# Start-up rework: x loaded in four parts, lambdas and tables moved, first weight unit split in halves, idle tensor-engine products, order of the first ffn sums

A Trainium2 kernel in raw Bass, reviewed for correctness before it was run.

## The reference

~~~python
import math
import jax, jax.numpy as jnp
from jax import lax
import numpy as np
D_MODEL = 1024
BATCH = 1
SEQ = 512
DEPTH = 2
HEAD_DIM = 64
N_DIFF = 4
DIFF_V = 2 * HEAD_DIM
N_FOX = 8
N_SB = 8
N_BRANCH = 3
D_FF = 2816
Q_BLOCK = 128
EPS = 1e-6
SUBLN_EPS = 1e-5
A_QK = N_DIFF * 2 * HEAD_DIM
W_A = N_DIFF * DIFF_V
W_B = N_FOX * HEAD_DIM
W_C = N_SB * HEAD_DIM
IN_SIZES = (A_QK, A_QK, W_A, W_B, W_B, W_B, N_FOX, W_C, W_C, W_C, N_BRANCH * D_MODEL)
N_IN = 9 * 512 + N_FOX + N_BRANCH * D_MODEL
kernel_name = "hybrid_diff_fox_stickbreak_macaron"
def _rmsnorm(x, g, eps=EPS):
    x32 = x.astype(jnp.float32)
    y = x32 * lax.rsqrt(jnp.mean(x32 * x32, axis=-1, keepdims=True) + eps)
    return (y * g.astype(jnp.float32)).astype(x.dtype)
def _swiglu(x, w1, w3, w2):
    return (jax.nn.silu(x @ w1) * (x @ w3)) @ w2
def _alibi_slopes(n_heads):
    return jnp.asarray([2.0 ** (-8.0 * (h + 1) / n_heads) for h in range(n_heads)], jnp.float32)
def _sweep(block_fn, seq):
    out = lax.map(block_fn, jnp.arange(seq // Q_BLOCK))
    nb, b, h, qb, e = out.shape
    return out.transpose(1, 0, 3, 2, 4).reshape(b, nb * qb, h * e)
def _diff_attention(q, k, v, lq1, lk1, lq2, lk2, subln_g, lam_init):
    b, s = q.shape[:2]
    q = q.reshape(b, s, N_DIFF, 2, HEAD_DIM)
    k = k.reshape(b, s, N_DIFF, 2, HEAD_DIM)
    v = v.reshape(b, s, N_DIFF, DIFF_V)
    f32 = jnp.float32
    lam = (jnp.exp(jnp.sum(lq1.astype(f32) * lk1.astype(f32)))
           - jnp.exp(jnp.sum(lq2.astype(f32) * lk2.astype(f32))) + lam_init)
    slopes = _alibi_slopes(N_DIFF)[:, None, None, None]
    scale = 1.0 / math.sqrt(HEAD_DIM)
    key_pos = jnp.arange(s)
    def block(i):
        qb = lax.dynamic_slice_in_dim(q, i * Q_BLOCK, Q_BLOCK, axis=1)
        dist = (i * Q_BLOCK + jnp.arange(Q_BLOCK))[:, None] - key_pos[None, :]
        logits = (jnp.einsum('bqhcd,bkhcd->bhcqk', qb, k).astype(f32) * scale
                  - slopes * dist.astype(f32))
        logits = jnp.where(dist >= 0, logits, -jnp.inf)
        p = jax.nn.softmax(logits, axis=-1)
        attn = p[:, :, 0] - lam * p[:, :, 1]
        return jnp.einsum('bhqk,bkhe->bhqe', attn.astype(v.dtype), v)
    o = _sweep(block, s).reshape(b, s, N_DIFF, DIFF_V)
    o = _rmsnorm(o, subln_g, SUBLN_EPS) * (1.0 - lam_init)
    return o.reshape(b, s, W_A)
def _forgetting_attention(q, k, v, f_logit, f_bias):
    b, s = q.shape[:2]
    q = q.reshape(b, s, N_FOX, HEAD_DIM)
    k = k.reshape(b, s, N_FOX, HEAD_DIM)
    v = v.reshape(b, s, N_FOX, HEAD_DIM)
    f32 = jnp.float32
    log_f = jax.nn.log_sigmoid(f_logit.astype(f32) + f_bias.astype(f32))
    c = jnp.cumsum(log_f, axis=1).transpose(0, 2, 1)
    scale = 1.0 / math.sqrt(HEAD_DIM)
    key_pos = jnp.arange(s)
    def block(i):
        qb = lax.dynamic_slice_in_dim(q, i * Q_BLOCK, Q_BLOCK, axis=1)
        cq = lax.dynamic_slice_in_dim(c, i * Q_BLOCK, Q_BLOCK, axis=2)
        dist = (i * Q_BLOCK + jnp.arange(Q_BLOCK))[:, None] - key_pos[None, :]
        logits = (jnp.einsum('bqhd,bkhd->bhqk', qb, k).astype(f32) * scale
                  + cq[..., :, None] - c[..., None, :])
        logits = jnp.where(dist >= 0, logits, -jnp.inf)
        p = jax.nn.softmax(logits, axis=-1)
        return jnp.einsum('bhqk,bkhe->bhqe', p.astype(v.dtype), v)
    return _sweep(block, s)
def _stick_breaking_attention(q, k, v):
    b, s = q.shape[:2]
    q = q.reshape(b, s, N_SB, HEAD_DIM)
    k = k.reshape(b, s, N_SB, HEAD_DIM)
    v = v.reshape(b, s, N_SB, HEAD_DIM)
    f32 = jnp.float32
    scale = 1.0 / math.sqrt(HEAD_DIM)
    key_pos = jnp.arange(s)
    def block(i):
        qb = lax.dynamic_slice_in_dim(q, i * Q_BLOCK, Q_BLOCK, axis=1)
        dist = (i * Q_BLOCK + jnp.arange(Q_BLOCK))[:, None] - key_pos[None, :]
        strict = dist > 0
        z = jnp.einsum('bqhd,bkhd->bhqk', qb, k).astype(f32) * scale
        log_keep = jnp.where(strict, jax.nn.log_sigmoid(-z), 0.0)
        later = lax.cumsum(log_keep, axis=3, reverse=True) - log_keep
        w = jnp.where(strict, jnp.exp(jax.nn.log_sigmoid(z) + later), 0.0)
        return jnp.einsum('bhqk,bkhe->bhqe', w.astype(v.dtype), v)
    return _sweep(block, s)
def setup_inputs(seed: int = 0) -> dict:
    key = jax.random.key(seed)
    ks = jax.random.split(key, 24)
    f32 = jnp.float32
    def nrm(k, shape, fan_in):
        return jax.random.normal(k, shape, f32) * fan_in ** -0.5
    def gain(k, shape):
        return 1.0 + 0.05 * jax.random.normal(k, shape, f32)
    return {
        "x": jax.random.normal(ks[0], (BATCH, SEQ, D_MODEL), f32),
        "ffn1_norm": gain(ks[1], (DEPTH, D_MODEL)),
        "ffn1_w1": nrm(ks[2], (DEPTH, D_MODEL, D_FF), D_MODEL),
        "ffn1_w3": nrm(ks[3], (DEPTH, D_MODEL, D_FF), D_MODEL),
        "ffn1_w2": nrm(ks[4], (DEPTH, D_FF, D_MODEL), D_FF),
        "mix_norm": gain(ks[5], (DEPTH, D_MODEL)),
        "w_in": nrm(ks[6], (DEPTH, D_MODEL, N_IN), D_MODEL),
        "forget_bias": jax.random.uniform(ks[7], (DEPTH, N_FOX), f32, 1.0, 4.0),
        "diff_lq1": 0.1 * jax.random.normal(ks[8], (DEPTH, HEAD_DIM), f32),
        "diff_lk1": 0.1 * jax.random.normal(ks[9], (DEPTH, HEAD_DIM), f32),
        "diff_lq2": 0.1 * jax.random.normal(ks[10], (DEPTH, HEAD_DIM), f32),
        "diff_lk2": 0.1 * jax.random.normal(ks[11], (DEPTH, HEAD_DIM), f32),
        "diff_subln": gain(ks[12], (DEPTH, DIFF_V)),
        "proj_a": nrm(ks[13], (DEPTH, W_A, D_MODEL), W_A),
        "proj_b": nrm(ks[14], (DEPTH, W_B, D_MODEL), W_B),
        "proj_c": nrm(ks[15], (DEPTH, W_C, D_MODEL), W_C),
        "w_out": nrm(ks[16], (DEPTH, D_MODEL, D_MODEL), D_MODEL),
        "ffn2_norm": gain(ks[17], (DEPTH, D_MODEL)),
        "ffn2_w1": nrm(ks[18], (DEPTH, D_MODEL, D_FF), D_MODEL),
        "ffn2_w3": nrm(ks[19], (DEPTH, D_MODEL, D_FF), D_MODEL),
        "ffn2_w2": nrm(ks[20], (DEPTH, D_FF, D_MODEL), D_FF),
        "final_norm": gain(ks[21], (D_MODEL,)),
    }
def reference(x, ffn1_norm, ffn1_w1, ffn1_w3, ffn1_w2, mix_norm, w_in, forget_bias,
              diff_lq1, diff_lk1, diff_lq2, diff_lk2, diff_subln, proj_a, proj_b, proj_c,
              w_out, ffn2_norm, ffn2_w1, ffn2_w3, ffn2_w2, final_norm):
    split_idx = np.cumsum(IN_SIZES)[:-1].tolist()
    h = x
    b, s, _ = x.shape
    for l in range(DEPTH):
        h = h + 0.5 * _swiglu(_rmsnorm(h, ffn1_norm[l]), ffn1_w1[l], ffn1_w3[l], ffn1_w2[l])
        u = _rmsnorm(h, mix_norm[l])
        z = u @ w_in[l]
        (a_q, a_k, a_v, b_q, b_k, b_v, b_f, c_q, c_k, c_v, g) = jnp.split(z, split_idx, axis=-1)
        lam_init = 0.8 - 0.6 * math.exp(-0.3 * l)
        o_a = _diff_attention(a_q, a_k, a_v, diff_lq1[l], diff_lk1[l], diff_lq2[l],
                              diff_lk2[l], diff_subln[l], lam_init)
        o_b = _forgetting_attention(b_q, b_k, b_v, b_f, forget_bias[l])
        o_c = _stick_breaking_attention(c_q, c_k, c_v)
        gates = jax.nn.sigmoid(g.reshape(b, s, N_BRANCH, D_MODEL))
        m = (gates[:, :, 0] * (o_a @ proj_a[l])
             + gates[:, :, 1] * (o_b @ proj_b[l])
             + gates[:, :, 2] * (o_c @ proj_c[l]))
        h = h + m @ w_out[l]
        h = h + 0.5 * _swiglu(_rmsnorm(h, ffn2_norm[l]), ffn2_w1[l], ffn2_w3[l], ffn2_w2[l])
    return _rmsnorm(h, final_norm)
_drawn_inputs = setup_inputs
def setup_inputs(seed=0):
    import zlib
    import numpy as np
    out = dict(_drawn_inputs(seed))
    spreads = {}
    factors = {'diff_lq1': 3.531, 'diff_lk2': 3.203}
    for name, (base, spread) in spreads.items():
        noise = np.random.default_rng([zlib.crc32(name.encode()), seed]).standard_normal(out[name].shape)
        drawn = base * np.exp(spread * noise) if base else spread * noise
        out[name] = __import__('jax').numpy.asarray(drawn.astype(out[name].dtype))
    for name, factor in factors.items():
        out[name] = (out[name] * factor).astype(out[name].dtype)
    return out
~~~

## The kernel before

This version passed the check below.

Parts that the change does not touch are left out, as marked.

~~~python
from contextlib import ExitStack, contextmanager
import math
import numpy as np
import concourse.bass as bass
from concourse import mybir
F32 = mybir.dt.float32
F32R = mybir.dt.float32r
BF16 = mybir.dt.bfloat16
F16 = mybir.dt.float16
ACT = mybir.ActivationFunctionType
ALU = mybir.AluOpType
AX_X = mybir.AxisListType.X
P = 128
D_MODEL, SEQ, DEPTH, D_FF = 1024, 512, 2, 2816
HEAD = 64
N_DIFF, N_FOX, N_SB = 4, 8, 8
EPS, SUBLN_EPS = 1e-6, 1e-5
ND = D_MODEL // P
NF = D_FF // P
NQ = SEQ // P
NT = 4
SCALE = 1.0 / math.sqrt(HEAD)
LN_EXP = "natural_log_exp_and_others"
NEG = -1.0e30
UNIT = 8
SLOTS = 3
QK_TILES = 18
RAWS = SLOTS + 1
UP_UNITS = 2 * NF
W2_UNITS = 3
DOWN_UNITS = W2_UNITS * ND
FFN_UNITS = UP_UNITS + DOWN_UNITS
HEAD_UNITS = 9
TAIL_UNITS = 9
MIXER_UNITS = HEAD_UNITS * NT + TAIL_UNITS * ND // 2 + ND
LAYER_UNITS = 2 * FFN_UNITS + MIXER_UNITS
N_UNITS = DEPTH * LAYER_UNITS
PLAIN = 3
HALF = SEQ // 2
PIECES = 7
assert UP_UNITS % RAWS == 0 and 2 * PLAIN % SLOTS == 0 and MIXER_UNITS % SLOTS == 2
Q_OFF = [P * i * (i + 1) // 2 for i in range(NQ)]
K_OFF = [P * (j * NQ - j * (j - 1) // 2) for j in range(NQ)]
TRI = P * NQ * (NQ + 1) // 2
PT_OFF = K_OFF[:-1] + [K_OFF[-1] + P]
PT_SIZE = TRI + P
WIDE = 2 * P
V_COLS = 3 * 2 * SEQ
GAINS = 3 * DEPTH + 1
P_GAIN = 0
P_SUBLN = P_GAIN + GAINS * ND
P_FB = P_SUBLN + DEPTH
P_WF = P_FB + DEPTH
P_END = P_WF + DEPTH * ND * N_FOX
C_IDENT, C_ONES, C_SEL = 0, P, 2 * P
C_MASK = C_SEL + N_FOX + N_DIFF
C_EPS = C_MASK + 4
C_END = C_EPS + 2
R_IDENT, R_CAUSAL, R_STRICT, R_NEGTRI, R_NEGONES, ROUNDED = 0, 1, 2, 3, 4, 5
IN_BF16 = R_NEGTRI
TAIL_ORDER = (1, 2, 0)
LATE = tuple(range(PLAIN, NF, 2))
LO_ORDER = (0, 1, *range(2, NF - 2, 2), *LATE[:5], NF - 2, *LATE[5:])
LANDINGS = tuple(1 + DEPTH * (2 * (UP_UNITS // RAWS + DOWN_UNITS // SLOTS) + (MIXER_UNITS + SLOTS - 1 - k) // SLOTS)
                 for k in range(SLOTS))
ALIBI_L, ALIBI_R = 4 * N_FOX, 5 * N_FOX
def lam_init(layer):
    return 0.8 - 0.6 * math.exp(-0.3 * layer)
class Counts:
    def __init__(self, eng, sems):
        self.eng = eng
        self.reg, self.more, self.base = {}, {}, {}
        for s in sems:
            self.reg[s] = eng.alloc_register(f"count_{len(self.reg)}_{eng.engine}".replace(".", "_"))
            eng.reg_mov(self.reg[s], 0)
            self.more[s], self.base[s] = 0, 0
# ... lines 77 to 104 left out
def trunk(nc, x, stream, params, lambdas, const, const_r, const_b, out):
    ctx = ExitStack()
    with ctx:
        def sb(name, cols, dt=F32):
            return ctx.enter_context(nc.sbuf_tensor(name, [P, cols], dt))
        def sb_two(name, cols):
            with nc.sbuf_tensor(name + "_whole", [P, cols], F32) as values:
                pass
            return values, sb(name, cols, F32R)
        O_HI, O_LO = 0, 3 * NT * SEQ
        QK = 2 * O_LO
        PT_HI = QK + QK_TILES * SEQ
        PT_LO = PT_HI + PT_SIZE
        AREA = PT_LO + PT_SIZE
        assert AREA >= NF * 2 * SEQ
        M_HI, M_LO = QK, QK + ND * SEQ
# ... lines 121 to 146 left out
        def g_lo(f):
            return area[:, f * 2 * SEQ + SEQ:(f + 1) * 2 * SEQ]
        def half(hd):
            return slice(hd * HEAD, (hd + 1) * HEAD)
        def qk_tile(n):
# ... lines 152 to 171 left out
        FIRST, SECOND_LATE, BOTH_LATE = range(3)
# ... lines 173 to 176 left out
        ACROSS, TURNED, ALL = range(3)
        SUMS_AT = (NF - 1) * 2 * SEQ
# ... lines 179 to 193 left out
        DIFF, SCALED, SECOND, OWN, LAST = range(5)
# ... lines 195 to 214 left out
        def plain_tile(f):
            return tile(f)
        def first_square(d):
            return (tile(4), tile(6), bias_l, rstd[:])[d % 4]
        prob = [scratch[:, 2 * SEQ:2 * SEQ + TRI], scratch[:, 2 * SEQ + TRI:2 * SEQ + 2 * TRI]]
        acc = tile(7)
        ps = ctx.enter_context(nc.psum_tensor("ps", [P, 8, SEQ], F32))
        AUX, OB, SB0 = 2, 3, 4
        def slot(w, k, b=0):
            return w[:, (k * UNIT + b) * P:(k * UNIT + b + 1) * P]
        def stick_bank(j):
            spare = P if j == NQ - 1 else 0
            return ps[:, SB0 + j, spare:spare + (NQ - j) * P]
        def sem(name):
            return ctx.enter_context(nc.semaphore(name))
        x_landed = [sem(f"x_landed{k}") for k in range(2)]
        small_landed = sem("small_landed")
        const_set = sem("const_set")
        landed = [sem(f"landed{k}") for k in range(RAWS)]
        sum_set = sem("sum_set")
        snap_set = sem("snap_set")
        w_hi_set = sem("w_hi_set")
        w_set = sem("w_set")
        unit_done = sem("unit_done")
        vec_done = sem("vec_done")
# ... lines 240 to 287 left out
        tail_read = sem("tail_read")
        m_mid = sem("m_mid")
        m_hi_set = sem("m_hi_set")
        m_set = sem("m_set")
        y_set = sem("y_set")
        stored = sem("stored")
        block = ctx.enter_context(nc.Block())
        @block.sync
        def _(sp):
            half = ND * SEQ // 2
            sp.dma_start(par[:], params).then_inc(x_landed[0], 16)
            sp.dma_start(cst[:], const).then_inc(x_landed[0], 16)
            sp.dma_start(h[:, 0:half], x[:, 0:half]).then_inc(x_landed[0], 16)
            counts = Counts(sp, [w_set])
            def load(unit, k):
                sp.dma_start(w_raw[:, k * UNIT * P:(k + 1) * UNIT * P], stream[unit, :, :]).then_inc(landed[k], 16)
            load(0, 0)
            sp.dma_start(h[:, half:], x[:, half:]).then_inc(x_landed[1], 16)
            load(1, 1)
            load(2, 2)
            sp.dma_start(scratch[:, 0:ROUNDED * P], const_r).then_inc(small_landed, 16)
            sp.dma_start(scratch[:, 1024:1024 + 2 * SEQ], const_b).then_inc(small_landed, 16)
            sp.dma_start(scratch[:, 5 * SEQ:6 * SEQ], lambdas).then_inc(small_landed, 16)
            def load_at(unit, k):
                sp.dma_start(w_raw[:, k * UNIT * P:(k + 1) * UNIT * P],
                             stream[bass.ds(unit, 1), :, :].rearrange("a p n -> p (a n)")).then_inc(landed[k], 16)
            def load_next(unit, k):
                sp.wait_ge(w_set, counts.next(w_set))
                load_at(unit, k)
            def loads(base, first, n):
                with counts.turns(0, n // SLOTS) as i:
                    for k in range(SLOTS):
                        load_next(base + (i * SLOTS + (first + SLOTS + k)), k)
            def up_loads(base, order):
                load_at(base + SLOTS, SLOTS)
                for k in (*order, 3, 4, 5):
                    load_next(base + (RAWS + k), k % RAWS)
                def pair_loads(unit, k, n=2):
                    sp.wait_ge(w_set, counts.next(w_set, PIECES))
                    for j in range(n):
                        load_at(unit + j, k + j)
                with counts.turns(0, (NF - PLAIN - 1) // 2) as i:
                    pair_loads(base + (i * 4 + (2 * PLAIN + 4)), 2)
                    pair_loads(base + (i * 4 + (2 * PLAIN + 6)), 0)
                pair_loads(base + (UP_UNITS + 2), 2, 1)
            with counts.turns(0, DEPTH) as layer:
                base = layer * LAYER_UNITS
                up_loads(base, (0, 1, 2))
                loads(base, UP_UNITS, DOWN_UNITS)
                loads(base, FFN_UNITS, MIXER_UNITS - 5)
                end = base + (FFN_UNITS + MIXER_UNITS)
                load_next(end - 2, 0)
                load_next(end - 1, 1)
                load_next(end + 2, 2)
                load_next(end, 0)
                load_next(end + 1, 1)
                up_loads(end, (2, 0, 1))
                loads(end, UP_UNITS, DOWN_UNITS)
            for d in range(ND):
                sp.wait_ge(y_set, d + 1)
                sp.dma_start(out[:, d * SEQ:(d + 1) * SEQ], tile(d)).then_inc(stored, 16)
            sp.wait_ge(stored, 16 * ND)
            for k in range(SLOTS):
                sp.wait_ge(landed[k], 16 * LANDINGS[k])
        @block.gpsimd
        def _(pool):
            for layer in range(DEPTH):
                pool.wait_ge(forget_mm, layer + 1)
                pool.memset(q_rest(2, 0)[half(1), :].bitcast(F32), 0.0).then_inc(pads_set, 1)
                pool.wait_ge(pads_set, 4 * layer + 1)
                pool.memset(q_rest(2, 1)[half(0), :].bitcast(F32), 0.0).then_inc(pads_set, 1)
                for n, part in enumerate((PT_HI, PT_LO)):
                    pool.wait_ge(pads_set, 4 * layer + 2 + n)
                    zeros = area[:, part + PT_OFF[-1] - P:part + PT_OFF[-1]]
                    pool.memset(zeros.bitcast(F32), 0.0).then_inc(pads_set, 1)
        @block.tensor
        def _(pe):
            c = Counts(pe, [snap_set, w_set, u_set, acc_set, rstd_set, hid_set, g_set, h_set, wf_set, staged,
                            rows_set, qk_set, v_set, exp_set, prob_set, pt_set, o_sq, o_rstd, o_norm,
                            o_whole_set, o_set, tail_read, m_set, pads_set])
            def three(dst, hi, lo, x_hi, x_lo, start, stop, **kw):
                pe.matmul(dst, hi, x_hi, start=start, stop=False, **kw)
                pe.matmul(dst, hi, x_lo, start=False, stop=False, **kw)
# ... lines 371 to 373 left out
            def u_unit(bank, k, part=(0, UNIT), first=False):
                if part[0] == 0:
                    pe.wait_ge(w_set, c.next(w_set))
                for b in range(*part):
                    if first:
                        pe.wait_ge(u_set, c.next(u_set))
                    last = three(ps[:, bank, :], slot(w_hi, k, b), slot(w_lo, k, b), *u(b),
                                 start=b == 0, stop=b == UNIT - 1)
                return last
            def sum_of_squares():
                pe.wait_ge(acc_set, c.next(acc_set, ND))
                pe.matmul(ps[:, 7, :], ones, acc, start=True, stop=True).then_inc(ms_set, 1)
            def product(n, dst, x, start):
                pe.wait_ge(w_set, c.next(w_set))
                for k in range(4):
                    at = n * SEQ + k * P
# ... lines 390 to 392 left out
            def pair(s, first=False):
                both, late, across = (bank_part(s, n) for n in range(3))
                pe.wait_ge(hid_set, c.next(hid_set, 2 if first else 1))
                product(0, both, lambda k: tokens(FIRST, k), True)
                if first:
                    pe.wait_ge(u_set, c.next(u_set, 4))
                product(1, across, lambda k: token_sum(ACROSS, k), True)
                pe.wait_ge(snap_set, c.next(snap_set))
                if first:
                    pe.wait_ge(u_set, c.next(u_set, 4))
                product(2, both, lambda k: token_sum(TURNED, k), False)
                product(3, late, lambda k: tokens(SECOND_LATE, k), True)
                pe.wait_ge(snap_set, c.next(snap_set, 2))
                if first:
                    pe.wait_ge(u_set, c.next(u_set, 8))
                product(4, both, lambda k: token_half(k, 1), False)
                product(5, across, lambda k: tokens(BOTH_LATE, k), False)
                pe.wait_ge(snap_set, c.next(snap_set))
                product(6, both, lambda k: token_sum(ALL, k), False)
            def ffn(order):
                c.skip(w_set, order.index(0))
                u_unit(0, 0, first=True).then_inc(unit_done, 1)
                sum_of_squares()
                c.skip(w_set, order.index(1) - order.index(0) - 1)
                u_unit(1, 1).then_inc(unit_done, 1)
                c.skip(w_set, 1 - order.index(1))
                for f in range(1, PLAIN):
                    u_unit(2 * f, 2 * f % SLOTS).then_inc(unit_done, 1)
                    u_unit(2 * f + 1, (2 * f + 1) % SLOTS).then_inc(unit_done, 1)
                pair(0, first=True)
                with c.turns(0, (NF - PLAIN - 1) // 2) as _i:
                    pair(1)
                    pair(0)
                c.skip(hid_set, 2)
                pe.wait_ge(rstd_set, c.next(rstd_set))
                with c.turns(0, ND // 2) as _i:
                    for d in range(2):
                        pe.wait_ge(h_set, c.next(h_set))
                        for k in range(W2_UNITS):
                            pe.wait_ge(w_set, c.next(w_set))
                            for b in range(min(UNIT, NF - k * UNIT)):
                                f = k * UNIT + b
                                if LO_ORDER.index(f) >= max(map(LO_ORDER.index, range(f + 1))):
                                    pe.wait_ge(g_set, c.peek(g_set, LO_ORDER.index(f) + 1))
                                last = three(ps[:, 6 + d, :], slot(w_hi, k, b), slot(w_lo, k, b),
                                             g_hi(f), g_lo(f), start=f == 0, stop=f == NF - 1)
                            last.then_inc(unit_done, 1)
                c.skip(g_set, NF)
            def forget():
                pe.wait_ge(const_set, 2)
                pe.wait_ge(wf_set, c.next(wf_set))
                for k in range(ND):
                    at = PT_HI + k * P
                    last = three(ps[:, AUX, :], area[:, at:at + P], area[:, at + ND * P:at + ND * P + P], *u(k),
                                 start=k == 0, stop=k == ND - 1)
                last.then_inc(forget_mm, 1)
                pe.wait_ge(rstd_set, c.next(rstd_set))
            def scores(branch, hd):
                pe.wait_ge(rows_set, c.next(rows_set))
# ... lines 452 to 457 left out
                for i in range(NQ):
# ... lines 459 to 462 left out
                    pe.matmul(dst, q_rest(branch, hd)[:, m], k_bias(branch, hd)[:, 0:n], start=False, stop=True,
                              skip_group_check=True).then_inc(score_set, 1)
            def turn_probs(buf):
                for i in range(NQ):
# ... lines 467 to 479 left out
            def weighted_whole():
# ... lines 481 to 487 left out
                last.then_inc(o_mm, 1)
            def weighted(branch, hd, before=True):
                if hd == 0:
                    pe.wait_ge(v_set, c.next(v_set))
# ... lines 492 to 502 left out
            def stick_scores(hd):
# ... lines 504 to 508 left out
                for j in range(NQ):
# ... lines 510 to 513 left out
                    pe.matmul(dst, k[:, m], q_rest(2, hd)[:, SEQ - n:], start=False, stop=True,
                              skip_group_check=True).then_inc(score_set, 1)
            def stick_sums():
                for i in range(NQ):
# ... lines 518 to 526 left out
            def diff_norm(bank=AUX):
                pe.wait_ge(o_sq, c.next(o_sq))
                pe.matmul(ps[:, bank, :], ones, tile(7), start=True, stop=True).then_inc(o_ms, 1)
            def unit(k, first_block=0, end=UNIT, first=False, before=True):
                if first_block == 0 and (k > 1 or k == 0 and before):
                    pe.wait_ge(staged, c.next(staged, 1 if k else 2))
                last = u_unit(k % 2, k % SLOTS, (first_block, end), first)
                if end == UNIT:
# ... lines 535 to 615 left out
            def branch_products(k0, b0, banks, waits):
                for n, branch in enumerate(TAIL_ORDER):
# ... lines 618 to 622 left out
                    for k in range(NT):
                        b = b0 + n * NT + k
                        s, b = (k0 + b // UNIT) % SLOTS, b % UNIT
                        if b == 0:
                            pe.wait_ge(w_set, c.next(w_set))
                        at = (branch * NT + k) * SEQ
                        last = three(ps[:, banks[n], :], slot(w_hi, s, b), slot(w_lo, s, b),
                                     area[:, O_HI + at:O_HI + at + SEQ], area[:, O_LO + at:O_LO + at + SEQ],
                                     start=k == 0, stop=k == NT - 1)
                        if b == UNIT - 1 or k == NT - 1:
                            last.then_inc(unit_done if b == UNIT - 1 else proj_mm, 1)
            def tail():
                def products():
# ... lines 636 to 657 left out
                for d in range(2):
                    pe.wait_ge(h_set, c.next(h_set))
                    pe.wait_ge(tail_read, c.peek(tail_read, (2, 7)[d]))
                    pe.wait_ge(w_set, c.next(w_set))
                    out_blocks(d, range(UNIT - 1))
                for d in range(2):
                    out_blocks(d, (UNIT - 1,)).then_inc(unit_done, 1)
                for d in range(2, ND):
                    pe.wait_ge(h_set, c.next(h_set))
                    pe.wait_ge(w_set, c.next(w_set))
                    out_blocks(d, range(UNIT)).then_inc(unit_done, 1)
            with c.turns(0, DEPTH) as _l:
                ffn((0, 1, 2))
                mixer()
                ffn((2, 0, 1))
            sum_of_squares()
        SQ = tile(5)
        def times(gain):
            return par[:, bass.ds(gain, 1)]
        wf_bank = area[:, PT_HI:PT_HI + 2 * ND * P]
        def neg_max(buf, i):
# ... lines 679 to 698 left out
        def _(act):
            c = Counts(act, [sum_set, *landed, unit_done, act_done, h_set, ms_set, gate_in, hid_set, forget_in,
                             staged, turned, score_set, max_set, probs_turned, sp_set, stick_set, o_mm, o_ms,
                             o_whole_set, o_norm, tail_read, m_mid])
            def hi(dst, src):
                return act.activation(dst, src, ACT.Copy)
            def split(k, after=1, raw=None):
                raw = k if raw is None else raw
                if after:
                    act.wait_ge(unit_done, c.next(unit_done, after))
                act.wait_ge(landed[raw], c.next(landed[raw], 16))
                hi(w_hi[:, k * UNIT * P:(k + 1) * UNIT * P], w_raw[:, raw * UNIT * P:(raw + 1) * UNIT * P]
                   ).then_inc(w_hi_set, 1)
            def u_part(at, gain):
                act.activation(u_hi[:, bass.ds(at, SEQ)], h[:, bass.ds(at, SEQ)], ACT.Copy, scale=times(gain)
                               ).then_inc(u_hi_set, 1)
            def follow(at, gain):
                act.wait_ge(h_set, c.next(h_set))
                u_part(at, gain)
                act.activation(SQ, h[:, bass.ds(at, SEQ)], ACT.Square).then_inc(sq_set, 1)
            def norm():
                act.preload_act_table_set(LN_EXP)
# ... lines 721 to 723 left out
                act.wait_ge(act_done, c.next(act_done))
                act.activation(rstd[:], rstd[:], ACT.Exp, scale=-0.5).then_inc(rstd_set, 1)
            def silu(t):
                act.wait_ge(gate_in, c.next(gate_in))
                act.activation(t, t, ACT.Silu).then_inc(gate_out, 1)
            def hidden_hi(at):
                act.wait_ge(hid_set, c.next(hid_set))
                hi(area[:, bass.ds(at, SEQ)], area_whole[:, bass.ds(at + SEQ, SEQ)]).then_inc(g_hi_set, 1)
            def scaled(k, gain):
                act.activation(whole(SCALED, k), h_half(k, 1), ACT.Copy, scale=times(gain)).then_inc(u_hi_set, 1)
            def across_hi(k):
                act.wait_ge(sum_set, c.next(sum_set))
                hi(token_sum(ACROSS, k)[0], whole(DIFF, k)).then_inc(u_hi_set, 1)
            def turned_sum_hi(k):
                act.wait_ge(sum_set, c.next(sum_set, 1 if k else 5))
                hi(token_sum(TURNED, k)[0], whole(OWN, k)).then_inc(u_hi_set, 1)
            def all_sum_hi(k):
                act.wait_ge(sum_set, c.next(sum_set))
                hi(token_sum(ALL, k)[0], whole(LAST, k)).then_inc(u_hi_set, 1)
            def second_hi(k):
                hi(token_half(k, 1)[0], whole(SECOND, k)).then_inc(u_hi_set, 1)
            def product_done():
                act.wait_ge(unit_done, c.next(unit_done))
            def piece_hi(n, pair):
                if n == 0:
                    for k in (2 * pair, 2 * pair + 1):
                        act.wait_ge(landed[k], c.next(landed[k], 16))
                elif n in (1, 2, 5):
                    act.wait_ge(sum_set, c.next(sum_set, 2 if n == 1 else 1))
                hi(piece(w_hi, n), piece_source(n, pair)).then_inc(w_hi_set, 1)
            def snap(s, n):
                to = (gate_half(s, 0), up_half(s, 0), gate_half(s, 1), up_half(s, 1))[n]
                act.activation(to, bank_part(s, 2 if n == 1 else 0), ACT.Copy).then_inc(snap_set, 1)
            def pair_hi(s, at, first=False):
                product_done()
# ... lines 759 to 935 left out
            def output_rstd(bank=AUX):
# ... lines 937 to 939 left out
                act.wait_ge(act_done, c.next(act_done))
                act.activation(tile(7), tile(7), ACT.Exp, scale=-0.5).then_inc(o_rstd, 1)
            def rest_of_tile(t, project):
                values_hi(0)
# ... lines 944 to 1042 left out
            def mixer(layer, gain):
# ... lines 1044 to 1056 left out
                output_hi(0, NT - 1)
                def gates(splits=True):
                    for k in range(3):
                        if splits:
# ... lines 1061 to 1063 left out
                def mixed_hi(at):
                    c.skip(tail_read, 3)
                    act.wait_ge(m_mid, c.next(m_mid))
                    hi(area[:, bass.ds(at, SEQ)], tile(4)).then_inc(m_hi_set, 1)
                def pair(at):
                    split(0)
# ... lines 1070 to 1076 left out
                with c.turns(0, ND // 2 - 1) as i:
                    pair(i * (2 * SEQ))
                    gates()
                pair((ND - 2) * SEQ)
                for d in range(ND):
                    split(d % SLOTS)
                    follow(d * SEQ, gain + d)
            c.skip(h_set, 2)
            c.skip(tail_read, 9)
            for k in range(2):
                act.wait_ge(x_landed[k], 16 * (3 - 2 * k))
                for d in range(k * ND // 2, (k + 1) * ND // 2):
                    u_part(d * SEQ, P_GAIN + d)
                    if d % (ND // 2) == 1:
                        split(k, after=0)
            for d in range(ND):
                if d >= 4:
                    act.wait_ge(acc_set, d - 3)
                act.activation(first_square(d), h[:, d * SEQ:(d + 1) * SEQ], ACT.Square).then_inc(sq_set, 1)
            split(2, after=0)
            act.wait_ge(small_landed, 16 * 3)
            hi(cst_b[:], scratch[:, 0:IN_BF16 * P])
            hi(cst_r[:], scratch[:, IN_BF16 * P:ROUNDED * P]).then_inc(const_set, 1)
            act.wait_ge(lam_in, 1)
            act.activation(lam[:, 4:8], lam[:, 8:12], ACT.Exp).then_inc(lam_out, 1)
            with c.turns(0, DEPTH) as layer:
                ffn(layer * (3 * ND) + (P_GAIN + ND))
                mixer(layer, layer * (3 * ND) + (P_GAIN + 2 * ND))
                ffn(layer * (3 * ND) + (P_GAIN + 3 * ND))
            norm()
        @block.vector
        def _(dve):
            c = Counts(dve, [w_hi_set, w_set, sum_set, snap_set, unit_done, vec_done, h_set, sq_set, acc_set, u_hi_set,
                             rstd_set, gate_out, g_hi_set, qk_hi_set,
                             v_hi_set, score_set, exp_set, log_set, pt_hi_set, o_rstd, o_norm, o_rest_set, o_hi_set,
                             proj_mm, tail_read, m_mid, m_hi_set, prob_set, qk_set])
            def lo(dst, src, hi_part):
                return dve.tensor_tensor(dst, src, hi_part.bitcast(F32), ALU.subtract)
            def split(k, raw=None):
                dve.wait_ge(w_hi_set, c.next(w_hi_set))
                at = slice(k * UNIT * P, (k + 1) * UNIT * P)
                raw = k if raw is None else raw
                lo(w_lo[:, at], w_raw[:, raw * UNIT * P:(raw + 1) * UNIT * P], w_hi[:, at]).then_inc(w_set, 1)
                c.skip(w_set)
            def u_part(at, gain):
                dve.wait_ge(u_hi_set, c.next(u_hi_set))
                dve.scalar_tensor_tensor(u_lo[:, bass.ds(at, SEQ)], h[:, bass.ds(at, SEQ)], times(gain),
                                         u_hi[:, bass.ds(at, SEQ)].bitcast(F32), ALU.mult, ALU.subtract
                                         ).then_inc(u_set, 1)
            def add_square(square):
                dve.wait_ge(sq_set, c.next(sq_set))
                dve.tensor_tensor(acc, acc, square, ALU.add).then_inc(acc_set, 1)
                dve.wait_ge(acc_set, c.next(acc_set))
            def update(at, bank, factor, gain):
                dve.scalar_tensor_tensor(h[:, bass.ds(at, SEQ)], ps[:, bank, :], factor,
# ... lines 1132 to 1177 left out
            def sum_lo(parts, which, k):
                dve.wait_ge(u_hi_set, c.next(u_hi_set))
                lo(parts[1], whole(which, k), parts[0]).then_inc(u_set, 1)
            def piece_lo(n, pair):
                dve.wait_ge(w_hi_set, c.next(w_hi_set))
                lo(piece(w_lo, n), piece_source(n, pair), piece(w_hi, n)).then_inc(w_set, 1)
                c.skip(w_set)
            def first_sum(pair):
                dve.wait_ge(w_set, c.value(w_set))
                r = raw_piece(pair, 0, 0)
                dve.tensor_tensor(r, raw_piece(pair, 1, 0), r, ALU.subtract).then_inc(sum_set, 1)
# ... lines 1189 to 1198 left out
            def all_four(pair):
                dve.wait_ge(w_set, c.value(w_set))
                r = raw_piece(pair, 0, 1)
                dve.tensor_tensor(r, r, tile(4), ALU.add).then_inc(sum_set, 1)
# ... lines 1203 to 1273 left out
            def ffn(gain):
# ... lines 1275 to 1278 left out
                across(3, own + 3)
                second(0, own + 4)
                second(1, own + 5)
                second(2, own + 6)
                second(3, own + 7)
                turned_sum(0, own)
                turned_sum(1, own + 1)
                turned_sum(2, own + 2)
                turned_sum(3, own + 3)
                sum_lo(token_sum(ACROSS, 0), DIFF, 0)
                sum_lo(token_sum(ACROSS, 1), DIFF, 1)
                sum_lo(token_sum(ACROSS, 2), DIFF, 2)
                sum_lo(token_sum(ACROSS, 3), DIFF, 3)
                all_sum(0, own + 4)
                all_sum(1, own + 5)
                all_sum(2, own + 6)
                all_sum(3, own + 7)
                split(0, raw=3)
                sum_lo(token_sum(TURNED, 0), OWN, 0)
                sum_lo(token_sum(TURNED, 1), OWN, 1)
                sum_lo(token_sum(TURNED, 2), OWN, 2)
                sum_lo(token_sum(TURNED, 3), OWN, 3)
                dve.wait_ge(rstd_set, c.next(rstd_set))
                plain_gate(0)
                sum_lo(token_sum(ALL, 0), LAST, 0)
                plain_up(0)
                split(1, raw=0)
# ... lines 1306 to 1336 left out
                last_pair_vec(0, (NF - 1) * (2 * SEQ))
                dve.memset(acc, 0.0).then_inc(vec_done, 1)
                dve.wait_ge(vec_done, c.next(vec_done))
                with c.turns(0, ND // 2) as i:
# ... lines 1341 to 1347 left out
            def forget(layer):
# ... lines 1349 to 1368 left out
                run_hi = run_rounded.bitcast(F32)
                lo(soft, run, run_rounded).then_inc(vec_done, 1)
                dve.wait_ge(vec_done, c.next(vec_done))
                def mask(k):
                    return cst[:, C_MASK + k:C_MASK + k + 1]
                dve.scalar_tensor_tensor(bias_l, run_hi, mask(0), base_l[:], ALU.mult, ALU.add).then_inc(vec_done, 1)
                dve.wait_ge(vec_done, c.next(vec_done))
                dve.scalar_tensor_tensor(bias_l, soft, mask(1), bias_l, ALU.mult, ALU.add).then_inc(vec_done, 1)
                dve.wait_ge(vec_done, c.next(vec_done))
                stage(1, 1.0)
                dve.scalar_tensor_tensor(neg, run_hi, mask(2), base_r[:], ALU.mult, ALU.add).then_inc(vec_done, 1)
                dve.wait_ge(vec_done, c.next(vec_done))
                dve.scalar_tensor_tensor(neg, soft, mask(3), neg, ALU.mult, ALU.add).then_inc(forget_in, 1)
# ... lines 1382 to 1407 left out
            def block_max(buf, i):
                dve.wait_ge(score_set, c.next(score_set))
                dve.reduce_max(neg_max(buf, i), ps[:, SB0 + i, 0:(i + 1) * P], AX_X, negate=True).then_inc(max_set, 1)
            def share_out(buf, i, done):
                dve.wait_ge(exp_set, c.next(exp_set))
# ... lines 1413 to 1427 left out
            def turned_lo(j):
                dve.wait_ge(pt_hi_set, c.next(pt_hi_set))
                lo(keys(PT_LO, j), ps[:, SB0 + j, 0:(NQ - j) * P], keys(PT_HI, j)).then_inc(pt_set, 1)
            def stick_softplus(j):
                c.skip(score_set)
# ... lines 1433 to 1435 left out
            def softplus_lo(j):
                dve.wait_ge(pt_hi_set, c.next(pt_hi_set))
                lo(keys(PT_LO, j), key_block(1, j), keys(PT_HI, j)).then_inc(pt_set, 1)
            def stick_lo(j):
                dve.wait_ge(pt_hi_set, c.next(pt_hi_set))
# ... lines 1441 to 1495 left out
            def heads(t, layer, before):
# ... lines 1497 to 1577 left out
                output_whole(0)
            def gates(splits=True):
                for k in range(3):
                    if splits:
# ... lines 1582 to 1589 left out
            def mix(banks, at, inside):
# ... lines 1591 to 1605 left out
                dve.wait_ge(m_hi_set, c.next(m_hi_set))
                lo(area[:, bass.ds(at + M_LO, SEQ)], m, area[:, bass.ds(at + M_HI, SEQ)]).then_inc(m_set, 1)
            def mixer(layer, gain):
                forget(layer)
# ... lines 1610 to 1631 left out
                pair((ND - 2) * SEQ)
                dve.memset(acc, 0.0).then_inc(vec_done, 1)
                dve.wait_ge(vec_done, c.next(vec_done))
                for d in range(ND):
                    dve.wait_ge(unit_done, c.next(unit_done))
                    update(d * SEQ, 6 + d % 2, 1.0, gain + d)
                    split(d % SLOTS)
            dve.sem_inc(h_set, 2)
            dve.sem_inc(tail_read, 9)
            c.skip(h_set, 2)
            c.skip(tail_read, 9)
            dve.memset(acc, 0.0).then_inc(vec_done, 1)
            dve.wait_ge(vec_done, c.next(vec_done))
            for k in range(2):
                dve.wait_ge(x_landed[k], 16 * (3 - 2 * k))
                for d in range(k * ND // 2, (k + 1) * ND // 2):
                    u_part(d * SEQ, P_GAIN + d)
                    if d % (ND // 2) == 1:
                        split(k)
            for d in range(ND):
                add_square(first_square(d))
            split(2)
            dve.wait_ge(small_landed, 16 * 3)
            n = DEPTH * 2
            pairs = tile(4)[:, 0:n * HEAD]
            dve.tensor_tensor(pairs, SQ[:, 0:n * HEAD], SQ[:, n * HEAD:2 * n * HEAD], ALU.mult).then_inc(vec_done, 1)
            dve.wait_ge(vec_done, c.next(vec_done))
            dve.reduce_sum(lam[:, 8:8 + n], pairs.rearrange("p (a b) -> p a b", b=HEAD), AX_X).then_inc(lam_in, 1)
            dve.wait_ge(lam_out, 1)
            for layer in range(DEPTH):
                e = 4 + 2 * layer
                dve.tensor_tensor(lam[:, layer:layer + 1], lam[:, e + 1:e + 2], lam[:, e:e + 1], ALU.subtract).then_inc(vec_done, 1)
                dve.wait_ge(vec_done, c.next(vec_done))
                dve.tensor_scalar(lam[:, layer:layer + 1], lam[:, layer:layer + 1], -lam_init(layer), None,
                                  ALU.add).then_inc(vec_done, 1)
                dve.wait_ge(vec_done, c.next(vec_done))
                dve.tensor_scalar(lam[:, 2 + layer:3 + layer], par[:, P_SUBLN + layer:P_SUBLN + layer + 1],
                                  1.0 - lam_init(layer), None, ALU.mult).then_inc(vec_done, 1)
                dve.wait_ge(vec_done, c.next(vec_done))
            dve.tensor_copy(base_l[:], scratch[:, 1024:1024 + SEQ])
            dve.tensor_copy(base_r[:], scratch[:, 1024 + SEQ:1024 + 2 * SEQ]).then_inc(const_set, 1)
            with c.turns(0, DEPTH) as layer:
                ffn(layer * (3 * ND) + (P_GAIN + ND))
                mixer(layer, layer * (3 * ND) + (P_GAIN + 2 * ND))
                ffn(layer * (3 * ND) + (P_GAIN + 3 * ND))
            dve.wait_ge(rstd_set, c.next(rstd_set))
            for d in range(ND):
                g = P_GAIN + 3 * DEPTH * ND + d
                dve.scalar_tensor_tensor(tile(d), h[:, d * SEQ:(d + 1) * SEQ], par[:, g:g + 1], rstd[:],
                                         ALU.mult, ALU.mult).then_inc(y_set, 1)
# ... lines 1682 to 1740 left out
def small_params(a):
    p = np.zeros((P, P_END), np.float32)
    gains = []
    for n in range(DEPTH):
        gains += [a["ffn1_norm"][n], a["mix_norm"][n], a["ffn2_norm"][n]]
        p[:, P_SUBLN + n] = a["diff_subln"][n]
        p[:, P_FB + n] = np.tile(a["forget_bias"][n], P // N_FOX)
# ... lines 1748 to 1752 left out
def lambda_rows(a):
    rows = [a[f"diff_l{x}{m}"][n] for x in "qk" for n in range(DEPTH) for m in (1, 2)]
    return np.tile(np.concatenate(rows)[None, :], (P, 1))
def kernel(**inputs):
# ... lines 1757 to 1768 left out
    aps = [nc.dram_tensor(name, v.shape, F32, kind="ExternalInput").ap() for name, v in arrays.items()]
    out = nc.dram_tensor("out", (P, ND * SEQ), F32, kind="ExternalOutput").ap()
# ... lines 1771 to 1774 left out
~~~

## The change

The change shortens the time before the first useful matmul. It loads x in four parts, computes the lambdas while x is still in flight, and splits weight unit 0 in two halves so that the first products can begin early. Twelve products on zeroed memory keep the tensor engine busy in the meantime. The bias tables are now copied by the scalar engine. In every ffn the sum of squares follows the second unit, and the vector engine prepares unit 3's low part before the token sums.

~~~diff
--- before.py
+++ after.py
@@ -63,8 +63,9 @@
 LO_ORDER = (0, 1, *range(2, NF - 2, 2), *LATE[:5], NF - 2, *LATE[5:])
 LANDINGS = tuple(1 + DEPTH * (2 * (UP_UNITS // RAWS + DOWN_UNITS // SLOTS) + (MIXER_UNITS + SLOTS - 1 - k) // SLOTS)
                  for k in range(SLOTS))
 ALIBI_L, ALIBI_R = 4 * N_FOX, 5 * N_FOX
+IDLE_PRODUCTS = 12
 def lam_init(layer):
     return 0.8 - 0.6 * math.exp(-0.3 * layer)
 class Counts:
     def __init__(self, eng, sems):
@@ -226,9 +227,11 @@
             spare = P if j == NQ - 1 else 0
             return ps[:, SB0 + j, spare:spare + (NQ - j) * P]
         def sem(name):
             return ctx.enter_context(nc.semaphore(name))
-        x_landed = [sem(f"x_landed{k}") for k in range(2)]
+        x_landed = [sem(f"x_landed{k}") for k in range(4)]
+        warm_set = sem("warm_set")
+        lam_landed = sem("lam_landed")
         small_landed = sem("small_landed")
         const_set = sem("const_set")
         landed = [sem(f"landed{k}") for k in range(RAWS)]
         sum_set = sem("sum_set")
@@ -293,22 +296,26 @@
         stored = sem("stored")
         block = ctx.enter_context(nc.Block())
         @block.sync
         def _(sp):
-            half = ND * SEQ // 2
+            def load_x(k):
+                at = slice(2 * k * SEQ, (2 * k + 2) * SEQ)
+                sp.dma_start(h[:, at], x[:, at]).then_inc(x_landed[k], 16)
+            sp.dma_start(scratch[:, 5 * SEQ:6 * SEQ], lambdas).then_inc(lam_landed, 16)
             sp.dma_start(par[:], params).then_inc(x_landed[0], 16)
-            sp.dma_start(cst[:], const).then_inc(x_landed[0], 16)
-            sp.dma_start(h[:, 0:half], x[:, 0:half]).then_inc(x_landed[0], 16)
+            load_x(0)
             counts = Counts(sp, [w_set])
             def load(unit, k):
                 sp.dma_start(w_raw[:, k * UNIT * P:(k + 1) * UNIT * P], stream[unit, :, :]).then_inc(landed[k], 16)
             load(0, 0)
-            sp.dma_start(h[:, half:], x[:, half:]).then_inc(x_landed[1], 16)
+            load_x(1)
+            load_x(2)
+            sp.dma_start(cst[:], const).then_inc(x_landed[3], 16)
+            load_x(3)
             load(1, 1)
             load(2, 2)
             sp.dma_start(scratch[:, 0:ROUNDED * P], const_r).then_inc(small_landed, 16)
             sp.dma_start(scratch[:, 1024:1024 + 2 * SEQ], const_b).then_inc(small_landed, 16)
-            sp.dma_start(scratch[:, 5 * SEQ:6 * SEQ], lambdas).then_inc(small_landed, 16)
             def load_at(unit, k):
                 sp.dma_start(w_raw[:, k * UNIT * P:(k + 1) * UNIT * P],
                              stream[bass.ds(unit, 1), :, :].rearrange("a p n -> p (a n)")).then_inc(landed[k], 16)
             def load_next(unit, k):
@@ -329,8 +336,9 @@
                 with counts.turns(0, (NF - PLAIN - 1) // 2) as i:
                     pair_loads(base + (i * 4 + (2 * PLAIN + 4)), 2)
                     pair_loads(base + (i * 4 + (2 * PLAIN + 6)), 0)
                 pair_loads(base + (UP_UNITS + 2), 2, 1)
+            sp.wait_ge(u_set, 5)
             with counts.turns(0, DEPTH) as layer:
                 base = layer * LAYER_UNITS
                 up_loads(base, (0, 1, 2))
                 loads(base, UP_UNITS, DOWN_UNITS)
@@ -350,8 +358,9 @@
             for k in range(SLOTS):
                 sp.wait_ge(landed[k], 16 * LANDINGS[k])
         @block.gpsimd
         def _(pool):
+            pool.memset(area[:, 0:SEQ].bitcast(F32), 0.0).then_inc(warm_set, 1)
             for layer in range(DEPTH):
                 pool.wait_ge(forget_mm, layer + 1)
                 pool.memset(q_rest(2, 0)[half(1), :].bitcast(F32), 0.0).then_inc(pads_set, 1)
                 pool.wait_ge(pads_set, 4 * layer + 1)
@@ -411,11 +420,11 @@
                 product(6, both, lambda k: token_sum(ALL, k), False)
             def ffn(order):
                 c.skip(w_set, order.index(0))
                 u_unit(0, 0, first=True).then_inc(unit_done, 1)
-                sum_of_squares()
                 c.skip(w_set, order.index(1) - order.index(0) - 1)
                 u_unit(1, 1).then_inc(unit_done, 1)
+                sum_of_squares()
                 c.skip(w_set, 1 - order.index(1))
                 for f in range(1, PLAIN):
                     u_unit(2 * f, 2 * f % SLOTS).then_inc(unit_done, 1)
                     u_unit(2 * f + 1, (2 * f + 1) % SLOTS).then_inc(unit_done, 1)
@@ -438,9 +447,9 @@
                                              g_hi(f), g_lo(f), start=f == 0, stop=f == NF - 1)
                             last.then_inc(unit_done, 1)
                 c.skip(g_set, NF)
             def forget():
-                pe.wait_ge(const_set, 2)
+                pe.wait_ge(const_set, 1)
                 pe.wait_ge(wf_set, c.next(wf_set))
                 for k in range(ND):
                     at = PT_HI + k * P
                     last = three(ps[:, AUX, :], area[:, at:at + P], area[:, at + ND * P:at + ND * P + P], *u(k),
@@ -665,8 +674,11 @@
                 for d in range(2, ND):
                     pe.wait_ge(h_set, c.next(h_set))
                     pe.wait_ge(w_set, c.next(w_set))
                     out_blocks(d, range(UNIT)).then_inc(unit_done, 1)
+            pe.wait_ge(warm_set, 1)
+            for _n in range(IDLE_PRODUCTS):
+                pe.matmul(ps[:, 7, :], area[:, 0:P], area[:, 0:SEQ], start=True, stop=True)
             with c.turns(0, DEPTH) as _l:
                 ffn((0, 1, 2))
                 mixer()
                 ffn((2, 0, 1))
@@ -1082,24 +1094,33 @@
                     split(d % SLOTS)
                     follow(d * SEQ, gain + d)
             c.skip(h_set, 2)
             c.skip(tail_read, 9)
-            for k in range(2):
-                act.wait_ge(x_landed[k], 16 * (3 - 2 * k))
-                for d in range(k * ND // 2, (k + 1) * ND // 2):
-                    u_part(d * SEQ, P_GAIN + d)
-                    if d % (ND // 2) == 1:
-                        split(k, after=0)
-            for d in range(ND):
-                if d >= 4:
+            act.wait_ge(lam_in, 1)
+            act.activation(lam[:, 4:8], lam[:, 8:12], ACT.Exp).then_inc(lam_out, 1)
+            act.wait_ge(x_landed[0], 16 * 2)
+            u_part(0, P_GAIN)
+            act.wait_ge(landed[0], c.next(landed[0], 16))
+            hi(w_hi[:, 0:SEQ], w_raw[:, 0:SEQ]).then_inc(w_hi_set, 1)
+            u_part(SEQ, P_GAIN + 1)
+            hi(w_hi[:, SEQ:2 * SEQ], w_raw[:, SEQ:2 * SEQ]).then_inc(w_hi_set, 1)
+            for k in range(1, 4):
+                act.wait_ge(x_landed[k], 16 * 2 if k == 3 else 16)
+                u_part(2 * k * SEQ, P_GAIN + 2 * k)
+                u_part((2 * k + 1) * SEQ, P_GAIN + 2 * k + 1)
+            split(1, after=0)
+            act.activation(acc, h[:, 0:SEQ], ACT.Square).then_inc(acc_set, 1)
+            for d in range(1, ND):
+                if d >= 5:
                     act.wait_ge(acc_set, d - 3)
                 act.activation(first_square(d), h[:, d * SEQ:(d + 1) * SEQ], ACT.Square).then_inc(sq_set, 1)
-            split(2, after=0)
-            act.wait_ge(small_landed, 16 * 3)
+                if d == 4:
+                    split(2, after=0)
+            act.wait_ge(small_landed, 16 * 2)
             hi(cst_b[:], scratch[:, 0:IN_BF16 * P])
-            hi(cst_r[:], scratch[:, IN_BF16 * P:ROUNDED * P]).then_inc(const_set, 1)
-            act.wait_ge(lam_in, 1)
-            act.activation(lam[:, 4:8], lam[:, 8:12], ACT.Exp).then_inc(lam_out, 1)
+            hi(cst_r[:], scratch[:, IN_BF16 * P:ROUNDED * P])
+            hi(base_l[:], scratch[:, 1024:1024 + SEQ])
+            hi(base_r[:], scratch[:, 1024 + SEQ:1024 + 2 * SEQ]).then_inc(const_set, 1)
             with c.turns(0, DEPTH) as layer:
                 ffn(layer * (3 * ND) + (P_GAIN + ND))
                 mixer(layer, layer * (3 * ND) + (P_GAIN + 2 * ND))
                 ffn(layer * (3 * ND) + (P_GAIN + 3 * ND))
@@ -1284,17 +1305,17 @@
                 turned_sum(0, own)
                 turned_sum(1, own + 1)
                 turned_sum(2, own + 2)
                 turned_sum(3, own + 3)
+                split(0, raw=3)
                 sum_lo(token_sum(ACROSS, 0), DIFF, 0)
                 sum_lo(token_sum(ACROSS, 1), DIFF, 1)
                 sum_lo(token_sum(ACROSS, 2), DIFF, 2)
                 sum_lo(token_sum(ACROSS, 3), DIFF, 3)
                 all_sum(0, own + 4)
                 all_sum(1, own + 5)
                 all_sum(2, own + 6)
                 all_sum(3, own + 7)
-                split(0, raw=3)
                 sum_lo(token_sum(TURNED, 0), OWN, 0)
                 sum_lo(token_sum(TURNED, 1), OWN, 1)
                 sum_lo(token_sum(TURNED, 2), OWN, 2)
                 sum_lo(token_sum(TURNED, 3), OWN, 3)
@@ -1639,26 +1660,16 @@
             dve.sem_inc(h_set, 2)
             dve.sem_inc(tail_read, 9)
             c.skip(h_set, 2)
             c.skip(tail_read, 9)
-            dve.memset(acc, 0.0).then_inc(vec_done, 1)
-            dve.wait_ge(vec_done, c.next(vec_done))
-            for k in range(2):
-                dve.wait_ge(x_landed[k], 16 * (3 - 2 * k))
-                for d in range(k * ND // 2, (k + 1) * ND // 2):
-                    u_part(d * SEQ, P_GAIN + d)
-                    if d % (ND // 2) == 1:
-                        split(k)
-            for d in range(ND):
-                add_square(first_square(d))
-            split(2)
-            dve.wait_ge(small_landed, 16 * 3)
+            dve.wait_ge(lam_landed, 16)
             n = DEPTH * 2
             pairs = tile(4)[:, 0:n * HEAD]
             dve.tensor_tensor(pairs, SQ[:, 0:n * HEAD], SQ[:, n * HEAD:2 * n * HEAD], ALU.mult).then_inc(vec_done, 1)
             dve.wait_ge(vec_done, c.next(vec_done))
             dve.reduce_sum(lam[:, 8:8 + n], pairs.rearrange("p (a b) -> p a b", b=HEAD), AX_X).then_inc(lam_in, 1)
             dve.wait_ge(lam_out, 1)
+            dve.wait_ge(x_landed[0], 16 * 2)
             for layer in range(DEPTH):
                 e = 4 + 2 * layer
                 dve.tensor_tensor(lam[:, layer:layer + 1], lam[:, e + 1:e + 2], lam[:, e:e + 1], ALU.subtract).then_inc(vec_done, 1)
                 dve.wait_ge(vec_done, c.next(vec_done))
@@ -1667,10 +1678,25 @@
                 dve.wait_ge(vec_done, c.next(vec_done))
                 dve.tensor_scalar(lam[:, 2 + layer:3 + layer], par[:, P_SUBLN + layer:P_SUBLN + layer + 1],
                                   1.0 - lam_init(layer), None, ALU.mult).then_inc(vec_done, 1)
                 dve.wait_ge(vec_done, c.next(vec_done))
-            dve.tensor_copy(base_l[:], scratch[:, 1024:1024 + SEQ])
-            dve.tensor_copy(base_r[:], scratch[:, 1024 + SEQ:1024 + 2 * SEQ]).then_inc(const_set, 1)
+            u_part(0, P_GAIN)
+            dve.wait_ge(w_hi_set, c.next(w_hi_set))
+            lo(w_lo[:, 0:SEQ], w_raw[:, 0:SEQ], w_hi[:, 0:SEQ]).then_inc(w_set, 1)
+            c.skip(w_set)
+            u_part(SEQ, P_GAIN + 1)
+            dve.wait_ge(w_hi_set, c.next(w_hi_set))
+            lo(w_lo[:, SEQ:2 * SEQ], w_raw[:, SEQ:2 * SEQ], w_hi[:, SEQ:2 * SEQ])
+            for k in range(1, 4):
+                dve.wait_ge(x_landed[k], 16 * 2 if k == 3 else 16)
+                u_part(2 * k * SEQ, P_GAIN + 2 * k)
+                u_part((2 * k + 1) * SEQ, P_GAIN + 2 * k + 1)
+            split(1)
+            dve.wait_ge(acc_set, c.next(acc_set))
+            for d in range(1, ND):
+                add_square(first_square(d))
+                if d == 4:
+                    split(2)
             with c.turns(0, DEPTH) as layer:
                 ffn(layer * (3 * ND) + (P_GAIN + ND))
                 mixer(layer, layer * (3 * ND) + (P_GAIN + 2 * ND))
                 ffn(layer * (3 * ND) + (P_GAIN + 3 * ND))
~~~

## The check

The check is the build for the chip, then a run in the instruction-level simulator with its race detector on. The run must end, and the outputs must be finite and agree with the reference within bounds. The ways it can end:

A. it passes
B. a data race: two accesses to the same memory (SBUF, PSUM or DRAM) that nothing orders, a PSUM bank conflict among them
C. a semaphore race: a wait that different increments can meet, or an increment or clear that is not ordered with a wait and can change what the wait sees
D. deadlock or hang: instructions wait on each other for ever, whether the build finds the cycle, the simulator stops, or the run times out
E. NaN or inf turns up in an output or on the way
F. wrong values: finite, but they differ from the reference by more than the check allows
G. a read of memory that was never written or still holds another tile's data, or an access out of bounds
H. the build refuses the kernel: no space, an operand or instruction that the hardware rules do not allow, or a check of the builder such as low-precision accumulation
I. the chip stops the program with an error

## The review, before the run

**Unit 0 in halves (most delicate visible place).** The scalar engine now increments `w_hi_set` four times: two halves, `split(1)`, `split(2)`. The vector engine waits 1, 2, 3, 4, so the counts agree.

`w_set` still rises by three, but its first increment covers only columns `0:SEQ`. The second `lo(w_lo[:, SEQ:2 * SEQ], ...)` has no increment, and these depend on it:
- The PE reads blocks 4 to 7. In `u_unit(0, 0, first=True)`, block 4 waits for `u_set` 5. That comes from `u_part(4)`, later in the same vector queue, so the half is finished.
- SP refills raw slot 0 after `w_set` 1, which alone would overwrite `w_raw[:, SEQ:2*SEQ]` while it is being read. The new `sp.wait_ge(u_set, 5)` closes this. The scalar read of that half is covered through `w_hi_set` 2.

In-order completion within one engine was already relied on (`hi(cst_b[:], ...)` without an increment, before `cst_r`).

**acc and squares.** The scalar engine writes `acc` and makes `acc_set` 1. The vector engine waits for 1, then adds d=1..7, giving 8. The PE waits for `ND` = 8. `sq_set` has seven increments and seven waits.

Buffer reuse: d=5 rewrites `tile(6)` after `acc_set` 2 (add 1 done), d=6 after 3, d=7 after 4. d=4 takes `tile(4)`, last read by the lambda reduction, which `lam_in` orders. The two incrementers of `acc_set` are ordered by the vector engine's first wait. The removed `memset` took its matching `vec_done` wait with it.

**Loads.**
- `x_landed[0]`: par and x part 0, waited at 32.
- `x_landed[1]` and `[2]`: 16 each.
- `x_landed[3]`: cst and x part 3, waited at 32.
- `small_landed`: two DMAs, waited at 32.
- `ones` reaches the PE through `acc_set` 8, and the eps column reaches `norm` after the scalar engine's wait.

**Tables.** `const_set` now has one increment and the visible wait is 1. `base_l` and `base_r` are written by ScalarE and read by VectorE in `forget`, after many later scalar increments such as `rstd_set`. The Copy is exact for these table values.

The vector engine no longer waits for `small_landed`. Its first ffn step, `across`, appears to consume `SCALED`, whose `u_hi_set` comes after the table reads in the scalar queue.

**Idle products.** Pool zeroes all of `area[:, 0:SEQ]`, and `warm_set` orders this before the PE, so there is no unwritten read. Bank 7 is touched only by the PE until `ms_set`. The region is `g_hi(0)`, written after `rstd_set`, which follows `ms_set` and hence the idle products.

**Lambdas.** Order is `lam_landed`, products, `lam_in`, Exp, `lam_out`, with no cycle.

**Sum of squares after unit 1.** Weight unit 1 is split before each ffn, for both orders (0,1,2) and (2,0,1), so the PE does not need `norm` to reach it. The skips total the same.

**Earlier `split(0, raw=3)` on VectorE.** It waits for the scalar split, which needs unit 0 and `landed[3]`. A deadlock would need the scalar engine to run `all_sum_hi` before that split, because `all_sum` now follows it. The old vector order (split, then TURNED lows, then ALL lows after `rstd_set`) suggests the scalar split comes earlier.

**Least trust.** The hidden location of `whole(...)` matters most. The scalar engine used to enter its ffn after `lam_in`, which then followed every square addition. Now `scaled` can run while VectorE still adds squares 4 to 7 from `tile(4)`, `tile(6)`, `bias_l` and `rstd`. Likewise nothing orders early `DIFF`/`SCALED` writes after the idle reads of `area[:, 0:SEQ]`.

Five kinds of 4 × 256 columns make 5120, more than the eight 512-column tiles the code shows in scratch (up to `tile(7)`). They therefore probably lie in `area`, away from the first plain tiles, and both hazards then vanish.

Numerics are unchanged: a direct first square replaces adding it to zero.

Chances: A 74, B 13, C 2, D 6, E 1, F 1, G 1, H 1, I 1.

Forecast: A.

## The result

The version passed the check. It also gave the right result on a Trainium2 chip.

## Which parts matter

Each of these was run through the same check:

- the change without its part at lines 297 to 310 (from `half = ND * SEQ // 2`) of the kernel before: deadlocked ("DeadlockException: Deadlock detected! / simulate(): machine quiescent with 27 timeline(s) still parked — deadlock: /   core 0 I-10331: parked on SemWait { wait: SyncWait { sync_type: semaphore, id: 105, ant_name: Some("lam_landed"), wait_mode: sem_ge_imm, wait_value: Some(16), wait_reg: None }, receive_overhead_ns: 7 }")
- the change without its part at lines 1086 to 1296 (from `for k in range(2):`) of the kernel before: deadlocked ("DeadlockException: Deadlock detected! / simulate(): machine quiescent with 25 timeline(s) still parked — deadlock: /   core 0 I-10333: parked on SemWait { wait: SyncWait { sync_type: semaphore, id: 133, ant_name: Some("lam_out"), wait_mode: sem_ge_imm, wait_value: Some(1), wait_reg: None }, receive_overhead_ns: 11 }")
- the change without its part at lines 1643 to 1672 (from `dve.memset(acc, 0.0).then_inc(vec_done, 1)`) of the kernel before: deadlocked ("DeadlockException: Deadlock detected! / simulate(): machine quiescent with 25 timeline(s) still parked — deadlock: /   core 0 I-10335: parked on SemWait { wait: SyncWait { sync_type: semaphore, id: 100, ant_name: Some("x_landed0"), wait_mode: sem_ge_imm, wait_value: Some(48), wait_reg: None }, receive_overhead_ns: 11 }")

## Why

The version passes; where the printed code lets a weakened order be traced, another one replaces it. The three runs with a part left out show that the start-up blocks of the loader, the scalar engine and the vector engine must change together. They do not test the finer points, which rest on the code.

**The three runs.**
- Without the new loads, nothing printed increments `lam_landed`. The vector engine's first wait after its `sem_inc` lines, `dve.wait_ge(lam_landed, 16)`, parks.
- Without the scalar block (lines 1086 to 1296, so also without the move of `split(0, raw=3)`), the old queue stands at `x_landed[0]` for 48 before its `Exp`. The new loader gives 32, from `par` and x part 0. The vector engine has given `lam_in` and waits for `lam_out`, which is the printed line. The scalar engine's own stop is not printed.
- Without the vector block, the old vector code asks `x_landed[0]` for 48 before it reaches the lambdas. The tool prints that wait.

**Unit 0 in halves.** `w_set` 1 now means columns 0 to 511, which are blocks 0 to 3. The second `lo` has no increment.
- At block 4 the tensor engine waits for `u_set` 5. That increment comes from `u_part` of block 4, later in the vector queue than the second `lo`. The `lo` itself waited for the second `w_hi_set`.
- The loader's `load_next` for raw slot 0 waits only for `w_set` 1. The new `sp.wait_ge(u_set, 5)` keeps that load behind both readers of the second half. Without it the load could overwrite `w_raw[:, SEQ:2 * SEQ]` while it is read (not run).
- The wait cannot close a cycle. `par`, x parts 0 to 2, unit 0 and the lambdas are issued above it.

**Squares.** The scalar engine writes `acc` and gives `acc_set` 1. Seven additions bring it to 8, which `sum_of_squares` awaits. `first_square` reuses `tile(6)`, `bias_l` and `rstd` at d=5, 6, 7, after `acc_set` 2, 3, 4, that is after additions 1, 2, 3. An extra `sq_set` increment ahead of the seven would let each addition start one square early (not run).

**Lambdas.** The vector engine gives `lam_in` before it waits for `lam_out`. The scalar engine waits for `lam_in` before anything that depends on x. `lam_in` is given ahead of the vector engine's wait, so the scalar engine's wait can be met and `lam_out` follows.

**Idle products.** The pool zeroes all of `area[:, 0:SEQ]`, and `pe.wait_ge(warm_set, 1)` orders that first, so no unwritten NaN is read. All twelve use bank 7 with `start=True`. The later `sum_of_squares` starts afresh on the same engine.

**Tables.** `const_set` has one printed increment, on the last copy, and the tensor engine waits for 1. A wait left at 2 would never be met by that increment (not run). The vector engine reaches `plain_gate(0)` only after `rstd_set`, which the scalar engine gives after its table reads.

**Moved steps in `ffn`.** In the first ffn, unit 1 needs `w_set` 2, and both engines reach its split before the squares are finished. `sum_of_squares` takes no `w_set`, so its move leaves the skips intact. `split(0, raw=3)` depends on a scalar split in lines left out; the pass shows that the orders fit.

**Not settled.** The scalar engine can now enter `ffn` while additions 4 to 7 are pending. Where `whole(...)` lies is left out. The pass found no conflict, but the separating line is not shown. No run removes `u_set` 5, the idle products or either `ffn` move alone.

## On a chip

The second half of unit 0 reaches the tensor engine with no increment of its own, only through later work in the vector queue. The Trainium skill, "VectorE: DVE Perf Modes", says that the drain between Vector operations is not a visibility fence, but the stale reads it reports are same-engine ones with no semaphore between two consecutive operations; here the tensor engine waits for an increment on a later Vector operation. The reported chip result was right; whether the twelve idle products save any time is shown by nothing here.

## The review in hindsight

The forecast was right. The deciding step was the trace of unit 0: it saw that `w_set` 1 alone would let slot 0 be refilled under a reader, and that "The new `sp.wait_ge(u_set, 5)` closes this." The counts for `acc_set` and `x_landed` were worked out with numbers, and the lambda signals were put in order by name. The printed wait for 48 on `x_landed0` is the old block's count, which the 32 that the review counted for the new loads cannot meet.

Two closings were weaker than the verdict. The overlap of early scalar work with pending squares was dismissed with "They therefore probably lie in `area`", from a guessed column count; the pass agrees, but the line that decides it is left out. For the table reads the review leaned on what `across` "appears to consume". The visible `dve.wait_ge(rstd_set, c.next(rstd_set))` before `plain_gate(0)` orders the later writes of the plain tiles after them.

## What to carry to other kernels

When one step is split so that its first part gives the old signal, list every waiter on that signal, the loader that refills the buffer included, and find what now covers the second part. When loads are regrouped over semaphores, add up the new increments and change every engine's waits together: here, leaving out the new start-up block of the loader, of the scalar engine or of the vector engine ended in a deadlock. Where two engines hand a value to and fro, check that neither waits for an answer before it has given the signal on which that answer depends.
